# A change to a kernel

A Trainium2 kernel in raw Bass. Each change is traced through the code before it is run; then its result is given, and at the end why.

## The inputs

From the reference program:

~~~python
D_MODEL = 1024
BATCH = 1
SEQ = 512
DEPTH = 2
HEAD_DIM = 64
SB_HEADS = 4
MLA_HEADS = 4
RWKV_HEADS = 8
SB_WIDTH = SB_HEADS * HEAD_DIM
MLA_WIDTH = MLA_HEADS * HEAD_DIM
RWKV_WIDTH = RWKV_HEADS * HEAD_DIM
MIX_WIDTH = SB_WIDTH + MLA_WIDTH + RWKV_WIDTH
MLA_Q_LORA = 192
MLA_KV_LORA = 128
MLA_NOPE_DIM = 64
MLA_ROPE_DIM = 32
MLA_V_DIM = HEAD_DIM
ROPE_THETA = 10000.0
RWKV_DECAY_LORA = 64
RWKV_AAA_LORA = 64
RWKV_GATE_LORA = 128
RWKV_GN_EPS = 64e-5
SB_COLS = 3 * SB_WIDTH
MLA_COLS = MLA_Q_LORA + MLA_KV_LORA + MLA_ROPE_DIM
RWKV_COLS = 3 * RWKV_WIDTH + RWKV_DECAY_LORA + RWKV_AAA_LORA + RWKV_GATE_LORA
IN_COLS = SB_COLS + MLA_COLS + RWKV_COLS
D_FF = 2816
CONV_WIDTH = 3
Q_BLOCK = 128
LN_EPS = 1e-5
RMS_EPS = 1e-6
DEEPNORM_ALPHA = (2 * DEPTH) ** 0.25
DEEPNORM_BETA = (8 * DEPTH) ** -0.25
N_MIXERS = 2
N_LAYERS_A = (DEPTH + N_MIXERS - 1) // N_MIXERS
N_LAYERS_B = DEPTH // N_MIXERS
LRU_WIDTH = D_MODEL
LRU_HEADS = 4
CONV_WIDTH_2 = 4
LRU_C = 8.0
def setup_inputs(seed=0):
    out = dict(first_inputs(seed))
    for name, value in second_inputs(seed + 1).items():
        if name != "x":
            out[name + "_2"] = value
    return out
def setup_inputs(seed=0):
    import zlib
    import numpy as np
    out = dict(_drawn_inputs(seed))
    spreads = {}
    factors = {'mla_q_norm': 8.0,
     'mla_kv_norm': 8.0,
     'rwkv_w2': 8.0,
     'rwkv_a0': 7.211,
     'rwkv_k_k': 5.611,
     'rwkv_k_a': 4.78,
     'rwkv_gn_g': 8.0,
     'rwkv_gn_b': 8.0,
     'ffn_conv_b': 8.0,
     'norm_mix_g_2': 3.414,
     'lru_b_y_2': 8.0,
     'lru_b_in_2': 5.911,
     'lru_conv_b_2': 5.516,
     'lru_b_a_2': 8.0,
     'lru_b_x_2': 8.0,
     'lru_b_out_2': 22.199,
     'norm_ffn_g_2': 3.641,
     'pool_scale_2': 4.137}
    for name, (base, spread) in spreads.items():
        noise = np.random.default_rng([zlib.crc32(name.encode()), seed]).standard_normal(out[name].shape)
        drawn = base * np.exp(spread * noise) if base else spread * noise
        out[name] = __import__('jax').numpy.asarray(drawn.astype(out[name].dtype))
    for name, factor in factors.items():
        out[name] = (out[name] * factor).astype(out[name].dtype)
    return out
~~~

## The kernel

This version passes the check below. Parts that the changes do not touch are left out, as marked.

~~~python
from contextlib import ExitStack, contextmanager
import numpy as np
import concourse.bass as bass
from concourse import mybir
F32 = mybir.dt.float32
F32R = mybir.dt.float32r
BF16 = mybir.dt.bfloat16
I32 = mybir.dt.int32
ALU = mybir.AluOpType
ACT = mybir.ActivationFunctionType
AX_X = mybir.AxisListType.X
P = 128
S = 512
D = 1024
KT = D // P
CHUNK = KT * P
BLOCKS = S // P
DEPTH = 2
HD = 64
# ... lines 20 to 31 left out
C_MLA, C_SB, C_WAG = 0, 3, 9
C_UP, C_LORA = 11, 14
# ... lines 34 to 36 left out
C_WO = 26
C_FFN = []
# ... lines 39 to 57 left out
    def chunk(self, s, i=0):
        return self.pair0 * 2 + s + i * 2
    def landed(self, s, i=0):
        return (self.pair0 + s // 2 + i + 1) * 16
    def use(self, s, i=0):
        return self.bank(s, s % 2) + i
    def bank(self, s, parity):
        return self.use0[parity] + uses_before(s, parity, self.special, self.both)
def place1(layer):
    return Place(layer * (LC // 2), [layer * USES1[0], layer * USES1[1]], SPECIAL1,
                 BOTH1)
# ... lines 69 to 77 left out
    at, out = 0, {}
# ... lines 79 to 81 left out
    return out, at
# ... lines 83 to 89 stand in the diff
    c = np.zeros((P, NVC), np.float32)
    i, j = np.arange(P)[:, None], np.arange(P)[None, :]
    same = (i // HD) == (j // HD)
    def put(name, a, n=0):
        c[:, VC[name] + n:VC[name] + n + a.shape[1]] = a
    put("ident", (i == j))
    put("alpha", np.float32(ALPHA) * (i == j))
    put("neg_sb", np.where(j >= i, NEG, 0.0))
# ... lines 98 to 103 stand in the diff
    put("tri_incl", r <= t)
    put("upper_half", r < 32)
    put("lower_half", r >= 32)
# ... lines 107 to 124 left out
POOL_LOW = (1, 3, 5)
# ... lines 126 to 133 stand in the diff
def sums_before(k):
    return 2 + sum(SUMS[:k])
def sq_sums_before(k):
    return sum(SQ_SUMS[:k])
# ... lines 138 to 140 left out
def lows_before(k, turned=False):
    shared = len(POOL_LOW) * min(k, 3)
    return highs_before(k, turned) - shared
# ... lines 144 to 147 left out
def deferred_before(k):
    return sum(1 for d in DEFERRED if d < k)
# ... lines 150 to 154 left out
    def __init__(self, eng, sem, apart=None):
        self.eng, self.sem, self.base, self.n, self.apart = eng, sem, 0, 0, apart
# ... lines 157 to 159 left out
        wait = self.apart or type(self.eng).wait_ge
# ... lines 161 to 169 left out
def build(nc, x_in, stream, mod_stream, vecs1, vecs2, consts, bands, c_rows, out):
    ctx = ExitStack()
    with ctx:
# ... lines 173 to 175 left out
        def at(name, shape, offset, dt=F32):
            size = 4 * int(np.prod(shape[1:]))
            assert offset + size <= limit, (name, offset, size, limit)
            return nc.alloc_sbuf_tensor_at(name, shape, dt, offset=offset)
# ... lines 180 to 190 left out
        raw = sb("raw", [P, 2, CHUNK])
        wh = sb("wh", [P, 2, KT, P], F32R)
        wl = sb("wl", [P, 2, KT, P], F32R)
# ... lines 194 to 200 left out
        small = sb("small", [P, 16, 8])
        stat = sb("stat", [P, 4, 8])
        cc = sb("cc", [P, 4, 8])
        vcol = sb("vcol", [P, KT, 4], F32R)
        front_at = top[0]
        top[0] += 16384
        krv_at = top[0]
# ... lines 208 to 210 left out
        norm_sum = at("norm_sum", [P, S], krv_at)
        norm_sq = at("norm_sq", [P, S], krv_at + 2048)
        sq = at("sq", [P, 2, S], krv_at + 4096)
        nt = at("nt", [P, 2, S], krv_at + 12288)
        mean_t = at("mean_t", [P, S], krv_at + 8192)
# ... lines 216 to 221 stand in the diff
        r0 = top[0]
# ... lines 223 to 261 left out
        bl = rg("bl", [P, 2, 4, S])
# ... lines 263 to 279 left out
        lkT = rg("lkT", [P, 4, S])
# ... lines 281 to 289 left out
        pb = at("pb", [P, 2, 8, HD], decay_at)
# ... lines 291 to 297 left out
        hf = rg("hf", [P, 2, S])
        ua = rg("ua", [P, S + 4])
        cv = rg("cv", [P, S])
        gel = rg("gel", [P, S])
# ... lines 302 to 322 left out
        dbank = [ctx.enter_context(nc.psum_tensor(f"dense{i}", [P, S], F32)) for i in range(2)]
        aux = [ctx.enter_context(nc.psum_tensor(f"aux{i}", [P, S], F32)) for i in range(6)]
        def sem(name):
            return ctx.enter_context(nc.semaphore(name))
        def const(name, rows=slice(0, P), n=None, off=0):
            n = n if n is not None else dict(CONSTS)[name]
            return cst[rows, VC[name] + off:VC[name] + off + n]
        def vec(name, t, rows=slice(0, P)):
            return pv[rows, bass.ds(V1[name] + t, 1)]
# ... lines 332 to 338 left out
        hi_done = sem("hi_done")
        lo_done = sem("lo_done")
        pe_chunk = sem("pe_chunk")
        pe_half, hi_half, lo_half = sem("pe_half"), sem("hi_half"), sem("lo_half")
        bank_free = [sem("bank0_read"), sem("bank1_read")]
# ... lines 344 to 348 left out
        sq_ready, sums_tile, sums_pe = sem("sq_ready"), sem("sums_tile"), sem("sums_pe")
# ... lines 350 to 355 stand in the diff
        vtok_pe, vtok_ready = sem("vtok_pe"), sem("vtok_ready")
# ... lines 357 to 373 left out
        rkk_ready, bonus_pe, hats_ready = sem("rkk_ready"), sem("bonus_pe"), sem("hats_ready")
# ... lines 375 to 382 stand in the diff
        uw_pe, u_read0, u_read1 = sem("uw_pe"), sem("uw_read0"), sem("uw_read1")
# ... lines 384 to 386 left out
        wo_pe, sq_added = sem("wo_pe"), sem("sq_added")
# ... lines 388 to 397 left out
            sem("th_ready"), sem("a2_ready"), sem("m2_ready"), sem("m_ready"), sem("h_ready"))
# ... lines 399 to 405 stand in the diff
        NU = len(UNITS)
# ... lines 407 to 426 left out
        EXP_AT = range(16, 20)
# ... lines 428 to 434 stand in the diff
            pl = place1(k // 2)
            if k % 2:
                return bank_free[m % 2], pl.use(C_FFN[2][1] + m % 2, m // 2) + 1
            return bank_free[m % 2], pl.bank(C_WO + 5 + m // 2, m % 2)
# ... lines 439 to 505 left out
        def _(pe):
            def split_product(o, w, w_rows, k_rhs, first, last):
                (slot, cols), (h, l) = w, k_rhs
                a = wh[w_rows, slot].rearrange("p k m -> p (k m)")[:, cols:cols + P]
                b = wl[w_rows, slot].rearrange("p k m -> p (k m)")[:, cols:cols + P]
                pe.matmul(o, a, h, start=first, stop=False)
                pe.matmul(o, a, l, start=False, stop=False)
                return pe.matmul(o, b, h, start=False, stop=last)
# ... lines 514 to 548 left out
            def shared_low(tile_at, pool_at):
                def wait(k):
                    if k in POOL_LOW:
                        pe.wait_ge(xl_pool, pool_at + POOL_LOW.index(k) + 1)
                    else:
                        before = sum(1 for t in POOL_LOW if t < k)
                        pe.wait_ge(xl_ready, tile_at + k - before + 1)
                return wait
            def paired(pl, s, q, tile, order, h=xh, l=xl):
# ... lines 558 to 571 left out
                for j in range(2):
                    pe.wait_ge(lo_half, 2 * q + j + 1)
                    pe.wait_ge(bank_free[j], pl.use(s + j, 1))
                    for k in range(KT):
                        if k == 4:
                            pe.wait_ge(lo_done, pl.chunk(s + j, 1) + 1)
                        m = triple(s + j, k, h, l)
                    m.then_inc(pe_chunk, 1)
            def arriving(pl, s, q, count, tile, order=range(KT), h=xh, l=xl):
                paired(pl, s, q, tile, order, h, l)
                with pe.Fori(2, count // 2) as i:
# ... lines 583 to 590 stand in the diff
                    pe.wait_ge(sums_tile, sums_before(k) + 8)
                pe.matmul(aux[4 if square else 5][:], const("ones"),
                          norm_sq[:] if square else norm_sum[:], start=True, stop=True)\
                    .then_inc(sums_pe if square else mean_pe, 1)
# ... lines 595 to 603 stand in the diff
                        if half == 0:
                            pe.wait_ge(lo_done, pl.chunk(s + j) + 1)
# ... lines 606 to 633 stand in the diff
                                          (xh[:, t, :], xl[:, t, :]), t == 0, t == KT - 1)
                        if t == 3:
                            m.then_inc(pe_half, 1)
                        if t == KT - 1:
# ... lines 638 to 644 stand in the diff
                        m = triple(s + 2 + j, t)
# ... lines 646 to 652 stand in the diff
# ... lines 653 to 935 left out
            def inverses(L, pl):
# ... lines 937 to 963 left out
# ... lines 964 to 970 stand in the diff
# ... lines 971 to 997 left out
            def scan_chunks(L, b):
# ... lines 999 to 1005 stand in the diff
# ... lines 1006 to 1014 left out
                for p in range(4):
                    for e in range(2):
                        for c in range(2):
                            r, u = HALVES[c], uw[HALVES[c], s, 2 * p + e, 0, :]
                            o = aux[4 + c][HALVES[e], p * HD:(p + 1) * HD]
                            pe.matmul(o, bl[r, 0, p, span(b, e)], u, start=p == 0, stop=False,
                                      skip_group_check=True)
# ... lines 1022 to 1029 left out
                for p in range(4):
                    for e in range(2):
                        for c in range(2):
                            r, u = HALVES[c], uw[HALVES[c], s, 2 * p + e, 0, :]
# ... lines 1034 to 1040 stand in the diff
                            r = HALVES[c]
                            o = dbank[c][HALVES[e], p * HD:(p + 1) * HD]
# ... lines 1043 to 1079 left out
            for L in range(DEPTH):
                pl = place1(L)
                behind = 0
                if L == 0:
                    paired(pl, C_MLA, L * 2, in_turn(xl_ready, 0), range(KT))
# ... lines 1085 to 1091 stand in the diff
                for s in range(C_SB + 1 + behind, C_WAG + 1):
# ... lines 1093 to 1211 left out
            def pool_mix(g):
                pe.wait_ge(z_out, 4 * g + 4)
                for e in range(2):
# ... lines 1215 to 1218 left out
                    for s in range(BLOCKS):
                        z = z_tok[:, g, s, e * P:(e + 1) * P]
                        n = P if s == BLOCKS - 1 else P + 16
                        t = pe.matmul(o[:, s * P:s * P + n], z, band[:, 2 * g + (s == 0), 0:n],
                                      start=s == 0, stop=s == BLOCKS - 1, skip_group_check=True)
                    t.then_inc(pool_pe, 1)
# ... lines 1225 to 1231 stand in the diff
            norm_sums(6)
            pool_tokens(1)
            for j in range(2):
                pe.wait_ge(bank_free[j], pl.use(C_F1 + j))
# ... lines 1236 to 1238 left out
            pe.wait_ge(z_out, 4)
# ... lines 1240 to 1260 left out
        def _(act):
# ... lines 1262 to 1282 left out
            def rest(pl, s):
                slot = s % 2
                act.wait_ge(pe_chunk, pl.chunk(s) + 1)
                act.activation(wh[:, slot, 4:8].rearrange("p k m -> p (k m)"),
                               raw[:, slot, 4 * P:8 * P], ACT.Copy).then_inc(hi_done, 1)
            def square(k, m):
# ... lines 1289 to 1295 stand in the diff
                    act.wait_ge(sums_tile, sums_before(k) + m - 1)
                act.activation(sq[:, m % 2, :], x[:, m, :], ACT.Square).then_inc(sq_ready, 1)
            def squares(pl, k, s, m, i):
                act.wait_ge(bank_free[s % 2], pl.use(s, i) + 1)
                square(k, m)
            def norm_stats(k):
                act.wait_ge(var_ready, k + 1)
# ... lines 1303 to 1317 stand in the diff
                act.activation(vcol[:, :, 1], b, ACT.Copy).then_inc(vec_hi, 1)
            def ahead_hi(k, m, gain):
# ... lines 1320 to 1328 stand in the diff
                for m in range(KT):
                    act.wait_ge(n_mul, 8 * k + m + 1)
                    if k in IN_PLACE:
                        act.wait_ge(tile_used, 8 * in_place_before(k) + m + 1)
                    act.activation(xh[:, m, :], x[:, m, :], ACT.Identity, bias=vec(b, m))\
                        .then_inc(xh_ready, 1)
# ... lines 1335 to 1341 stand in the diff
                act.wait_ge(xl_ready, lows_before(k, True) + n + 1)
                act.activation(x[:, m, :], x[:, m, :], ACT.Identity, bias=vec(b, m))\
# ... lines 1344 to 1375 left out
            def projections(L, pl):
                behind = 2 if L and 1 in DEFERRED else 0
                if behind:
# ... lines 1379 to 1384 left out
                    for j in range(2):
                        rest(pl, C_MLA + 2 + j)
# ... lines 1387 to 1393 stand in the diff
                        shift_tile(1, n, "ln2_b")
                    act.wait_ge(vecs_ready, L + 1)
                else:
                    act.wait_ge(vecs_ready, L + 1)
                    early(pl, C_MLA, L * 2)
                    for j in range(2):
                        rest(pl, C_MLA + j)
                        act.activation(cq[:, j, :], dbank[j][:], ACT.Copy).then_inc(bank_free[j], 1)
# ... lines 1402 to 1608 left out
            def scan_chunks(L):
                act.wait_ge(inv_turned, L * 2 + 1)
                halves = XT[:].rearrange("q p (n t) -> q (p n) t", t=HD)
                act.activation(halves[:, :, 0:32], xT32[:], ACT.Copy,
                               scale=const("upper_half")).then_inc(xt_ready, 1)
                act.activation(halves[:, :, 32:64], xT32[:], ACT.Copy,
# ... lines 1615 to 1621 stand in the diff
                                   aux[2 + b % 2][:, 0:256].rearrange("q (h t) -> q h t", h=8),
                                   ACT.Copy, scale=const("lower_half")).then_inc(p_read, 1)
# ... lines 1624 to 1673 left out
            for L in range(DEPTH):
# ... lines 1675 to 1699 left out
                    turned_tiles(k, "ln1_b", pl, up, q)
# ... lines 1701 to 1705 left out
                for g, tiles in enumerate(GROUPS1):
                    up, down = C_FFN[g]
                    for i in range(tiles):
# ... lines 1709 to 1716 left out
                        else:
                            done(pl, up, i)
                        act.wait_ge(gel_ready, t)
# ... lines 1720 to 1726 stand in the diff
                        else:
                            src = TURNED[0] if early_chunks else dbank[0]
# ... lines 1729 to 1744 left out
                            shift_tile(k, i - 3, "ln1_b")
# ... lines 1746 to 1765 left out
            def modulated(k, bias, behind=None):
# ... lines 1767 to 1771 left out
                for m in range(KT):
                    act.wait_ge(n_mul, n0 + m + 1)
                    if behind is not None:
                        act.wait_ge(tile_used, 8 * in_place_before(k) + m + 1)
# ... lines 1776 to 1782 stand in the diff
# ... lines 1783 to 1785 left out
                act.activation(ua[:, 3:S + 3], dbank[j][:], ACT.Identity,
                               bias=vec2("b_in", m)).then_inc(bank_free[j], 1)
# ... lines 1788 to 1889 left out
            def ffn2(c0, q, k, lay, hid0, last):
# ... lines 1891 to 1902 left out
                def group(pg, h0, first, stats, end):
                    def up(i, j, src=dbank):
                        t = h0 + i * 2 + j
                        act.wait_ge(hf_ready, t)
# ... lines 1907 to 1913 stand in the diff
# ... lines 1914 to 1956 left out
# ... lines 1957 to 1963 stand in the diff
# ... lines 1964 to 1971 left out
        def _(dve):
            chain = Chain(dve, dve_chain)
            tt, stt, ts = dve.tensor_tensor, dve.scalar_tensor_tensor, dve.tensor_scalar
            MUL, ADD, SUB = ALU.mult, ALU.add, ALU.subtract
# ... lines 1976 to 1993 left out
            def rest(pl, s):
                slot = s % 2
                dve.wait_ge(hi_done, pl.chunk(s, 1) + 1)
                tt(wl[:, slot, 4:8].rearrange("p k m -> p (k m)"), raw[:, slot, 4 * P:8 * P],
                   wh[:, slot, 4:8].rearrange("p k m -> p (k m)").bitcast(F32), SUB)\
                    .then_inc(lo_done, 1)
            def refill(pl, s, i=0, more=True):
                if more:
                    prepare(pl.chunk(s, i) + 2, s % 2)
# ... lines 2003 to 2011 left out
            def variance_tile(k):
                if k < 4:
                    dve.wait_ge(mean_ready, 2 * k + 2)
                    dve.wait_ge(sums_pe, k + 1)
                    chain(stt(var_t[:], aux[4][:], 1.0 / D, var_t[:], MUL, SUB))
                    ts(var_t[:], var_t[:], 0.0, LN_EPS, ALU.max, ADD).then_inc(var_ready, 1)
                else:
                    dve.wait_ge(sums_pe, k + 1)
                    ts(var_t[:], aux[4][:], 1.0 / D, RMS_EPS, MUL, ADD).then_inc(var_ready, 1)
# ... lines 2021 to 2029 stand in the diff
                    .then_inc(xl_ready, 1)
            def vec_split(g, b, value):
# ... lines 2032 to 2034 left out
                tt(vcol[:, :, 3], b, vcol[:, :, 1].bitcast(F32), SUB).then_inc(vec_ready, 1)
            def ahead_lo(k, m, gain):
                h, l = (xh, xl) if k in IN_PLACE else (hidh, hidl)
                dve.wait_ge(xh_ready, highs_before(k) + m + 1)
                stt(l[:, m, :], x[:, m, :], gain, h[:, m, :].bitcast(F32), MUL, SUB)\
# ... lines 2040 to 2059 stand in the diff
                elif m >= 6:
                    early_half(q + 1, m - 6)
            def turned_tiles(k, g, b, pl, s, q):
                early_half(q, 0)
                for m in range(3):
# ... lines 2065 to 2077 stand in the diff
                        centre(k, m + lead)
                    if m + 1 < KT:
                        scale(m + 1)
                    if m not in POOL_LOW:
                        dve.wait_ge(xh_ready, highs_before(k, True) + m + 1)
                        stt(xl[:, m, :], x[:, m, :], vec(b, m), xh[:, m, :].bitcast(F32), ADD, SUB)\
                            .then_inc(xl_ready, 1)
                    between(pl, s, q, m)
            def centred_tiles(k, g, b, high):
                lead = 3
                for m in range(lead):
                    centre(k, m)
                variance_tile(k)
                dve.wait_ge(rstd_ready, norms_scaled(k) + 1)
                def scale(m):
                    dve.wait_ge(centred_x, 8 * k + m + 1)
                    if m >= 2:
                        dve.wait_ge(n_aff, 8 * k + m - 1)
                        if high:
                            dve.wait_ge(xl_ready, lows_before(k) + m - 1
                                        - sum(1 for t in POOL_LOW if t < m - 1))
                    normal(m, vec(g, m), True)
                scale(0)
                for m in range(KT):
                    if m + lead < KT:
                        centre(k, m + lead)
                    if m + 1 < KT:
                        scale(m + 1)
                    if high and m not in POOL_LOW:
                        dve.wait_ge(xh_ready, highs_before(k) + m + 1)
                        shifted_low(m, vec(b, m))
# ... lines 2109 to 2342 left out
            def inverses(L):
# ... lines 2344 to 2350 stand in the diff
                    prod = outer[:, 0:n * w].rearrange("q (t j) -> q t j", j=w)
                    chain(tt(prod, mrow[:, k + 1:32, k:k + 1].to_broadcast([P, n, w]),
# ... lines 2353 to 2356 left out
                dve.transpose(xT32[:].rearrange("q n t -> q t n"), inv[:]).then_inc(inv_turned, 1)
# ... lines 2358 to 2465 left out
            for L in range(DEPTH):
# ... lines 2467 to 2475 left out
                ahead = k in DEFERRED
# ... lines 2477 to 2488 stand in the diff
                            dve.wait_ge(wo_pe, L * 8 + 4 + a + 1)
                        else:
# ... lines 2491 to 2514 stand in the diff
                        m = g * MODS + off + 2 * i + j - mod_late(L)
# ... lines 2516 to 2524 left out
                    for i in range(tiles):
# ... lines 2526 to 2548 left out
                        dve.wait_ge(pe_chunk, pl.chunk(up + 1, i) + 1)
                        dve.wait_ge(hidl_ready, t)
# ... lines 2551 to 2557 stand in the diff
                            tt(hf[:, 0, :], gel[:], src[:], MUL).then_inc(bank_free[1], 1)
# ... lines 2559 to 2780 left out
        def _(pool):
            chain = Chain(pool, pool_chain, wait_apart)
            for n, s in enumerate((mod_done, mod_done, sums_tile, sums_tile)):
                pool.memset(small[:, 14, n:n + 1], 0.0).then_inc(s, 1)
            pool.wait_ge(in_landed, 48)
            def clear_sums(k, ready, value, centred=False):
# ... lines 2787 to 2793 stand in the diff
                chain(pool.memset(norm_sq[:], 0.0))
            def low_parts(k):
                for n, m in enumerate(POOL_LOW):
# ... lines 2797 to 2802 stand in the diff
                        pool.wait_ge(*x_added(k, m))
# ... lines 2804 to 2811 stand in the diff
                    pool.wait_ge(sq_ready, 8 * k + m + 1)
                    pool.tensor_tensor(norm_sq[:], norm_sq[:], sq[:, m % 2, :], ALU.add)\
                        .then_inc(sq_added if k < 4 else sums_tile, 1)
            for L in range(DEPTH):
# ... lines 2816 to 2863 left out
# ... lines 2864 to 2871 stand in the diff
                for b in range(BLOCKS):
                    pool.wait_ge(prep_read, L * 36 + 8 + 2 * b + 2)
# ... lines 2874 to 2884 stand in the diff
# ... lines 2885 to 2975 left out
    at = 0
# ... lines 2977 to 3024 left out
~~~

## The check

Each version is built for the chip and then run in the instruction-level simulator with its race detector on. The run must end, and the outputs must be finite and agree with the reference within bounds. A version can fail by a data race, a semaphore race, a deadlock, NaN or inf, wrong values, a read of memory that it has not written, or a refusal by the build. The simulator fills memory that was never written with NaN and refuses most reads of bytes that still belong to an earlier tile. The race detector takes semaphore waits and drains, with what follows from them, as order. Queue order serves between TensorE's matmuls and transposes, except in the row-tile case below; on another engine it does not order a compute instruction's write after an earlier compute instruction's read, whatever the distance. It also counts as data races, when nothing orders them, two engines on one PSUM bank and 32-partition quadrant, reads included; two matmuls from different row tiles of one tiling mode into one bank and quadrant; and two Pool instructions in which different Q7 cores both read or both write the same 16 partitions, the cores being counted from each operand's start partition. A wait on an engine's compute instruction covers its earlier compute instructions. Most reads of SBUF or PSUM bytes last written under another tensor's name are refused, padding included.

## Change 1, to the kernel above

~~~diff
--- before.py
+++ after.py
@@ -83,7 +83,7 @@
 V1, NV1 = columns(LAYER_VECS)
 V2, NV2 = columns(VECS2)
 CONSTS = [("ident", 128), ("alpha", 128), ("neg_sb", 128), ("neg_mla", 128), ("heads", 128), ("ones", 128),
-          ("eye2", 64), ("tri", 64), ("tri_incl", 64), ("upper_half", 1),
+          ("fold", 2), ("eye2", 64), ("tri", 64), ("tri_incl", 64), ("upper_half", 1),
           ("lower_half", 1), ("rope", S), ("chunk_mask", S)]
 VC, NVC = columns(CONSTS)
 def constants():
@@ -98,6 +98,7 @@
     put("neg_mla", np.where(j > i, NEG, 0.0))
     put("heads", same)
     put("ones", np.ones((P, P)))
+    put("fold", i % 2 == j[:, 0:2])
     r, t = i % HD, np.arange(HD)[None, :]
     put("eye2", r == t)
     put("tri", r < t)
@@ -126,8 +127,8 @@
 DEFERRED = (0, 1, 2, 5)
 IN_PLACE = (1, 5)
 WIDE = (0, 1, 2, 3, 5)
-SUMS = (8, 8, 8, 8, 7, 8, 7, 0, 7)
-SQ_SUMS = (7, 8, 7, 8)
+SUMS = (0, 8, 0, 8, 7, 8, 7, 7, 7)
+SQ_SUMS = (14, 8, 14, 8)
 STAGE_NORM = (None, 0, 1, 2, 4, None, 5, 7)
 def norms_scaled(k):
     return k - (k > 6)
@@ -216,6 +217,7 @@
         rstd_t = at("rstd_t", [P, S], krv_at + 10240)
         var_t = at("var_t", [P, S], krv_at + 16384)
         ahead_t = at("ahead_t", [P, 2, S], krv_at + 18432)
+        rows_t = at("rows_t", [P, 2 * P], krv_at + 22528)
         wag_at = top[0]
         wag = sb("wag", [P, 2, S])
         st = at("st", [P, 4, 4, HD], wag_at)
@@ -350,6 +352,7 @@
         var_ready, sd_ready, stat_ready, rstd_ready = (sem("var_ready"), sem("sd_ready"),
                                                        sem("stat_ready"), sem("rstd_ready"))
         tile_used, ahead_ready = sem("tile_used"), sem("ahead_ready")
+        rows_read, cols_pe = sem("rows_read"), sem("cols_pe")
         mean_ready, mean_pe, centred_x = sem("mean_ready"), sem("mean_pe"), sem("centred_x")
         n_mul, n_aff, xl_pool = sem("n_mul"), sem("n_aff"), sem("xl_pool")
         shift_a = sem("shift_a")
@@ -375,8 +378,9 @@
         zero_ready, prep_pe, prep_read = sem("zero_ready"), sem("prep_pe"), sem("prep_read")
         diag_upper = sem("diag_upper")
         diag_copied = sem("diag_copied")
-        lb_masked, n_masked, lk_masked = sem("lb_masked"), sem("n_masked"), sem("lk_masked")
-        eye_ready, pb_zero, inv_turned = sem("eye_ready"), sem("pb_zero"), sem("inv_turned")
+        lbk_masked, n_masked = sem("lbk_masked"), sem("n_masked")
+        cleared, inv_turned = sem("cleared"), sem("inv_turned")
+        rstd_copied = sem("rstd_copied")
         rsum_ready = sem("rsum_ready")
         xt_ready, p_pe, p_read, q_pe, q_added = (sem("xt_ready"), sem("p_pe"), sem("p_read"),
                                                  sem("q_pe"), sem("q_added"))
@@ -399,7 +403,7 @@
         gx_ready, y_add = sem("gx_ready"), sem("y_add")
         band_landed, vec_hi, vec_ready = sem("band_landed"), sem("vec_hi"), sem("vec_ready")
         zshift_pe, zshift_ready = sem("zshift_pe"), sem("zshift_ready")
-        z_pe, z_out, pool_pe, sq_pe = sem("z_pe"), sem("z_out"), sem("pool_pe"), sem("sq_pe")
+        z_pe, z_out, pool_pe = sem("z_pe"), sem("z_out"), sem("pool_pe")
         out_tile, out_done = sem("out_tile"), sem("out_done")
         UNITS = [(kind, pair, i, e) for kind in ("sb", "mla") for pair in range(2)
                  for i in range(BLOCKS) for e in range(2)]
@@ -428,7 +432,8 @@
         OUT_AT = {30: 2, 31: 0}
         OUT_ORDER = (2, 0, 1, 3)
         MODS = 24
-        AHEAD, TURNED, COLS = (aux[0], aux[1]), (aux[3], aux[4]), aux[2]
+        AHEAD, TURNED, COLS = (aux[0], aux[1]), (aux[3], dbank[1]), aux[2]
+        MEAN, RSTD = aux[5], aux[4]
         def mod_late(L):
             return 4 if 2 * L in DEFERRED else 0
         def x_added(k, m):
@@ -583,8 +588,8 @@
                     for j in range(2):
                         dense(pl, s + j, i, h, l)
             def spread(k, square):
-                if k in (0, 2) and square:
-                    pe.wait_ge(sq_added, sq_sums_before(k) + 7)
+                if k in (0, 2):
+                    pe.wait_ge(sq_added, sq_sums_before(k) + (14 if square else 13))
                 elif k < 4 and square:
                     pe.wait_ge(sq_added, sq_sums_before(k) + 8)
                 else:
@@ -595,9 +600,6 @@
             def ahead_pair(pl, s, n, k):
                 h, l = (xh, xl) if k in IN_PLACE else (hidh, hidl)
                 low0, used0 = lows_before(k), 8 * in_place_before(k)
-                mine = slice(0, 4) if k < 4 else slice(1, 4, 2)
-                ours = slice(0, 2) if k < 4 else mine
-                n_hi = 4 if k < 4 else 2
                 pe.wait_ge(vec_ready, vecs_split(k))
                 for half in range(2):
                     for j in range(2):
@@ -606,28 +608,46 @@
                         for t in range(4 * half, 4 * half + 4):
                             if j == 0:
                                 pe.wait_ge(xl_ready, low0 + t + 1)
-                            split_product(AHEAD[j][:], ((s + j) % 2, t * P), slice(0, P),
-                                          (h[:, t, :], l[:, t, :]), t == 0, t == KT - 1)
-                            m = pe.matmul(COLS[:, 8 * j:8 * j + n_hi], wh[:, (s + j) % 2, t, :],
-                                          vcol[:, t, mine], start=t == 0 and j == 0, stop=False,
-                                          skip_group_check=True)
+                            m = split_product(AHEAD[j][:], ((s + j) % 2, t * P), slice(0, P),
+                                              (h[:, t, :], l[:, t, :]), t == 0, t == KT - 1)
                             if j == 1 and k in IN_PLACE:
                                 m.then_inc(tile_used, 1)
-                            m = pe.matmul(COLS[:, 8 * j:8 * j + 2], wl[:, (s + j) % 2, t, :],
-                                          vcol[:, t, ours], start=False, stop=t == KT - 1,
-                                          skip_group_check=True)
-                        m.then_inc(pe_half if half == 0 else pe_chunk, 1)
+                        if j == 0:
+                            m.then_inc(pe_half if half == 0 else pe_chunk, 1)
                         if half == 0 and j == 0 and k < 4:
                             spread(k, False)
+                    m = vector_rows(k, half)
+                    m.then_inc(pe_half if half == 0 else pe_chunk, 1)
                     if half == 0:
                         spread(k, True)
-            def turned_pair(pl, s, n, tile):
+            def vector_rows(k, half):
+                mine = slice(0, 4) if k < 4 else slice(1, 4, 2)
+                n = 4 if k < 4 else 2
+                for t in range(4 * half, 4 * half + 4):
+                    pe.matmul(COLS[0:n, 0:2 * P], vcol[:, t, mine], wh[:, :, t, :],
+                              start=t == 0, stop=False)
+                    m = pe.matmul(COLS[0:2, 0:2 * P], vcol[:, t, mine][:, 0:2], wl[:, :, t, :],
+                                  start=False, stop=t == KT - 1)
+                return m
+            def vector_columns(k):
+                pe.wait_ge(rows_read, deferred_before(k) + 1)
+                n, ones = (4, const("fold", slice(0, 4))) if k < 4 else \
+                    (2, const("ones", slice(0, 2), 2))
+                for j in range(2):
+                    m = pe.matmul(COLS[:, 256 + 2 * j:258 + 2 * j], rows_t[0:n, P * j:P * j + P],
+                                  ones, start=j == 0, stop=True, skip_group_check=True)
+                m.then_inc(cols_pe, 1)
+            def turned_pair(pl, s, n, k, tile):
                 q = halves(n)
                 for t in range(KT):
                     tile(t)
+                    if t == 3:
+                        vector_columns(k)
                     for j in range(2):
                         if t == 0:
                             pe.wait_ge(lo_half, 2 * q + j + 1)
+                            if j == 1:
+                                pe.wait_ge(bank_free[1], pl.use(s + 1) - 1)
                         if t == 4:
                             pe.wait_ge(lo_done, pl.chunk(s + j) + 1)
                         m = split_product(TURNED[j][:], ((s + j) % 2, t * P), slice(0, P),
@@ -638,7 +658,7 @@
                             m.then_inc(pe_chunk, 1)
                 for j in range(2):
                     pe.wait_ge(lo_half, 2 * (q + 1) + j + 1)
-                    pe.wait_ge(bank_free[j], pl.use(s + j, 1) - 2)
+                    pe.wait_ge(bank_free[j], pl.use(s + j, 1) - 2 + 2 * j)
                     for t in range(KT):
                         if t == 4:
                             pe.wait_ge(lo_done, pl.chunk(s + j, 1) + 1)
@@ -646,7 +666,7 @@
                     m.then_inc(pe_chunk, 1)
             def deferred(pl, s, n, k, count, tile):
                 ahead_pair(pl, s, n, k)
-                turned_pair(pl, s + 2, n, tile)
+                turned_pair(pl, s + 2, n, k, tile)
                 with pe.Fori(3, count // 2) as i:
                     for j in range(2):
                         dense(pl, s + j, i, xh, xl)
@@ -964,7 +984,7 @@
                 for _ in range(3):
                     pe.matmul(aux[0][:], const("ident"), cst[:, 0:S], start=True, stop=True)
                 pe.wait_ge(inv_turned, L * 2 + 2)
-                pe.wait_ge(pb_zero, L + 1)
+                pe.wait_ge(cleared, 2 * L + 2)
                 product(0)
                 mix_begin(L, pl, 5, 0)
                 product(1)
@@ -999,7 +1019,7 @@
                 k, s = L * 4 + b, b % 2
                 pe.wait_ge(u_read0, k + 1)
                 pe.wait_ge(u_read1, k + 1)
-                pe.wait_ge(lb_masked, k + 1)
+                pe.wait_ge(lbk_masked, 2 * k + 1)
                 pe.wait_ge(gz_read, k * 4)
                 for p in range(4):
                     for e in range(2):
@@ -1034,7 +1054,7 @@
                             o = dbank[c][HALVES[e], p * HD:(p + 1) * HD]
                             pe.matmul(o, u, bl[r, 1, p, span(b, e)], start=p == 0, stop=False,
                                       skip_group_check=True)
-                pe.wait_ge(lk_masked, k + 1)
+                pe.wait_ge(lbk_masked, 2 * k + 2)
                 for p in range(4):
                     for e in range(2):
                         for c in range(2):
@@ -1085,7 +1105,7 @@
                 elif 1 in DEFERRED:
                     behind = 2
                     ahead_pair(pl, C_MLA, L * 2, 1)
-                    turned_pair(pl, C_MLA + 2, L * 2, shared_low(lows_before(1, True), 3))
+                    turned_pair(pl, C_MLA + 2, L * 2, 1, shared_low(lows_before(1, True), 3))
                 else:
                     paired(pl, C_MLA, L * 2, shared_low(lows_before(1), 3), range(KT))
                 latent_sums(L)
@@ -1225,7 +1245,7 @@
             def pool_sums(m):
                 pe.wait_ge(sq_ready, 8 * 7 + m + 1)
                 add(1, sq[:, m % 2, :], m == 0, m == KT - 1)\
-                    .then_inc(sums_pe if m == KT - 1 else sq_pe, 1)
+                    .then_inc(sums_pe if m == KT - 1 else sums_tile, 1)
             pool_tokens(0)
             pe.wait_ge(vec_ready, vecs_split(4))
             pool_shift(0)
@@ -1289,7 +1309,7 @@
                 if m < 2:
                     act.wait_ge(sums_pe, k)
                 elif k in (0, 2):
-                    act.wait_ge(sq_added, sq_sums_before(k) + max(1, m - 2))
+                    act.wait_ge(sq_added, sq_sums_before(k) + max(2, 2 * m - 4))
                 elif k in (1, 3):
                     act.wait_ge(sq_added, sq_sums_before(k) + m - 1)
                 else:
@@ -1303,15 +1323,20 @@
                 act.activation(stat[:, 2, 0:4], stat[:, 2, 0:4], ACT.Sqrt).then_inc(sd_ready, 1)
             def mean_stats(k):
                 act.wait_ge(mean_pe, k + 1)
-                act.activation(mean_t[:], aux[5][:], ACT.Copy, scale=1.0 / D)\
-                    .then_inc(mean_ready, 1)
-                act.activation(var_t[:], aux[5][:], ACT.Square, scale=1.0 / D)\
-                    .then_inc(mean_ready, 1)
+                act.activation(mean_t[:], MEAN[:], ACT.Copy, scale=1.0 / D).then_inc(mean_ready, 1)
+                act.wait_ge(mean_ready, 2 * k + 1)
+                act.activation(var_t[:], mean_t[:], ACT.Square).then_inc(mean_ready, 1)
             def root_stats(k):
                 act.wait_ge(var_ready, k + 1)
                 act.activation(var_t[:], var_t[:], ACT.Ln).then_inc(sd_ready, 1)
                 act.wait_ge(sd_ready, k + 1)
-                act.activation(rstd_t[:], var_t[:], ACT.Exp, scale=-0.5).then_inc(rstd_ready, 1)
+                act.activation(RSTD[:], var_t[:], ACT.Exp, scale=-0.5).then_inc(rstd_ready, 1)
+                if k == 5:
+                    act.activation(rstd_t[:], var_t[:], ACT.Exp, scale=-0.5)\
+                        .then_inc(rstd_copied, 1)
+            def rows_out(k):
+                n = 4 if k < 4 else 2
+                act.activation(rows_t[0:n, :], COLS[0:n, 0:2 * P], ACT.Copy).then_inc(rows_read, 1)
             def vec_split(g, b):
                 if g is not None:
                     act.activation(vcol[:, :, 0], g, ACT.Copy, scale=-1.0)
@@ -1320,9 +1345,11 @@
                 dst = xh if k in IN_PLACE else hidh
                 act.activation(dst[:, m, :], x[:, m, :], ACT.Copy, scale=gain)\
                     .then_inc(xh_ready, 1)
-            def between(pl, s, q, m):
+            def between(pl, s, q, m, k):
                 if m in (0, 2):
                     rest(pl, s + m // 2)
+                    if m:
+                        rows_out(k)
                 elif m >= 6:
                     early_half(pl, s + 2, q + 1, m - 6)
             def turned_tiles(k, b, pl, s, q):
@@ -1335,7 +1362,7 @@
                     if m in POOL_LOW:
                         act.activation(x[:, m, :], x[:, m, :], ACT.Identity, bias=vec(b, m))\
                             .then_inc(n_aff, 1)
-                    between(pl, s, q, m)
+                    between(pl, s, q, m, k)
             OWN_LOW = tuple(m for m in range(KT) if m not in POOL_LOW)
             def shift_tile(k, n, b):
                 m = OWN_LOW[n]
@@ -1387,7 +1414,7 @@
                     for j in range(2):
                         act.wait_ge(ahead_ready, 2 * deferred_before(1) + j + 1)
                         act.activation(cq[:, j, :], ahead_t[:, j, :], ACT.Identity,
-                                       bias=small[:, 12, 4 * j + 1:4 * j + 2])\
+                                       bias=small[:, 12, 2 * j + 1:2 * j + 2])\
                             .then_inc(bank_free[j], 1)
                     act.activation(ckv[:], TURNED[0][:], ACT.Copy).then_inc(bank_free[0], 1)
                     for n in range(len(OWN_LOW)):
@@ -1615,7 +1642,7 @@
                                scale=const("lower_half")).then_inc(xt_ready, 1)
                 for b in range(BLOCKS):
                     act.wait_ge(p_pe, L * 4 + b + 1)
-                    act.wait_ge(pb_zero, L + 1)
+                    act.wait_ge(cleared, 2 * L + 2)
                     if b >= 2:
                         act.wait_ge(q_pe, L * 4 + b - 1)
                     act.activation(pb[:, b % 2, :, 0:32],
@@ -1720,7 +1747,7 @@
                         if early_chunks and i == 0:
                             act.wait_ge(ahead_ready, 2 * deferred_before(k) + 1)
                             act.activation(cv[:], ahead_t[:, 0, :], ACT.Identity,
-                                           scale=vec("conv2", 0), bias=small[:, 12, 2:3])
+                                           scale=vec("conv2", 0), bias=small[:, 12, 4:5])
                             act.wait_ge(conv_done, t)
                             act.activation(ua[:, 2:S + 2], ahead_t[:, 0, :], ACT.Identity,
                                            bias=small[:, 12, 1:2]).then_inc(bank_free[0], 1)
@@ -1776,7 +1803,7 @@
                     act.activation(xh[:, m, :], nt[:, m % 2, :], ACT.Identity,
                                    bias=bias(m)).then_inc(xh_ready, 1)
                     if behind is not None:
-                        between(*behind, m)
+                        between(*behind, m, k)
             act.wait_ge(fold_ready, 1)
             modulated(4, lambda m: mod[:, 0, m:m + 1])
             def conv_input(i, j):
@@ -1907,7 +1934,7 @@
                         if src is ahead_t:
                             act.wait_ge(ahead_ready, 2 * deferred_before(k) + j + 1)
                             act.activation(gel[:], ahead_t[:, j, :], ACT.Relu,
-                                           bias=small[:, 12, 4 * j + 1:4 * j + 2])\
+                                           bias=small[:, 12, 2 * j + 1:2 * j + 2])\
                                 .then_inc(bank_free[j], 1)
                         else:
                             act.activation(gel[:], src[j][:], ACT.Relu)\
@@ -1957,7 +1984,7 @@
             def pool_square(m):
                 act.wait_ge(y_add, 8 + m + 1)
                 if m >= 2:
-                    act.wait_ge(sq_pe, m - 1)
+                    act.wait_ge(sums_tile, sums_before(7) + m - 1)
                 act.activation(sq[:, m % 2, :], x[:, m, :], ACT.Square).then_inc(sq_ready, 1)
             pool_shift(0)
             norm_stats(6)
@@ -2021,9 +2048,9 @@
             def centre(k, m):
                 if m == 0:
                     dve.wait_ge(mean_ready, 2 * k + 1)
-                tt(x[:, m, :], x[:, m, :], mean_t[:], SUB).then_inc(centred_x, 1)
+                stt(x[:, m, :], MEAN[:], -1.0 / D, x[:, m, :], MUL, ADD).then_inc(centred_x, 1)
             def normal(m, gain, wide):
-                stt(nt[:, m % 2, :], x[:, m, :], gain, rstd_t[:] if wide else aux[4][:], MUL, MUL)\
+                stt(nt[:, m % 2, :], x[:, m, :], gain, aux[4][:], MUL, MUL)\
                     .then_inc(n_mul, 1)
             def shifted_low(m, shift):
                 stt(xl[:, m, :], nt[:, m % 2, :], shift, xh[:, m, :].bitcast(F32), ADD, SUB)\
@@ -2040,20 +2067,19 @@
                     .then_inc(xl_ready, 1)
             def ahead_out(k, pl, s, j, also=None):
                 dve.wait_ge(pe_chunk, pl.chunk(s + j) + 1)
-                v = small[:, 12, 4 * j:4 * j + 4]
+                if j == 0:
+                    dve.wait_ge(cols_pe, deferred_before(k) + 1)
+                    chain(dve.tensor_copy(small[:, 12, 0:4], COLS[:, 256:260]))
+                    if also is not None:
+                        tt(small[:, 12, 4:5], small[:, 12, 1:2], also, MUL)
                 if k < 4:
-                    for n in range(2):
-                        t = column(v, n, 8 * j + n, 8 * j + 2 + n)
-                    chain(t)
-                    if also is not None:
-                        tt(v[:, 2:3], v[:, 1:2], also, MUL)
-                    chain(stt(ahead_t[:, j, :], mean_t[:], v[:, 0:1], AHEAD[j][:], MUL, ADD))
-                    tt(ahead_t[:, j, :], ahead_t[:, j, :], rstd_t[:], MUL).then_inc(ahead_ready, 1)
+                    chain(stt(ahead_t[:, j, :], mean_t[:], small[:, 12, 2 * j:2 * j + 1],
+                              AHEAD[j][:], MUL, ADD))
+                    tt(ahead_t[:, j, :], ahead_t[:, j, :], RSTD[:], MUL).then_inc(ahead_ready, 1)
                 else:
-                    column(v, 1, 8 * j, 8 * j + 1)
+                    if j == 0:
+                        dve.wait_ge(rstd_copied, 1)
                     tt(ahead_t[:, j, :], AHEAD[j][:], rstd_t[:], MUL).then_inc(ahead_ready, 1)
-            def column(v, n, a, b):
-                return ts(v[:, n:n + 1], COLS[:, a:a + 1], COLS[:, b:b + 1], None, ADD)
             def between(pl, s, q, m):
                 if m in (1, 3):
                     rest(pl, s + m // 2)
@@ -2065,13 +2091,13 @@
                     centre(k, m)
                 variance_tile(k)
                 early_half(q, 1)
-                lead = 5
+                lead = 6
                 for m in range(3, lead):
                     centre(k, m)
                 dve.wait_ge(rstd_ready, norms_scaled(k) + 1)
                 def scale(m):
                     dve.wait_ge(centred_x, 8 * k + m + 1)
-                    stt(x[:, m, :], x[:, m, :], vec(g, m), rstd_t[:], MUL, MUL).then_inc(n_mul, 1)
+                    stt(x[:, m, :], x[:, m, :], vec(g, m), RSTD[:], MUL, MUL).then_inc(n_mul, 1)
                 scale(0)
                 for m in range(KT):
                     if m + lead < KT:
@@ -2344,7 +2370,7 @@
                 flat = "q a b -> q (a b)"
                 dve.wait_ge(diag_copied, L * 4 + 4)
                 chain(dve.transpose(mrow[:].rearrange(flat), diag[:].rearrange(flat)))
-                dve.wait_ge(eye_ready, L + 1)
+                dve.wait_ge(cleared, 2 * L + 1)
                 chain(dve.tensor_copy(inv[:, 1:32, 0:1], mrow[:, 1:32, 0:1]))
                 for k in range(1, 31):
                     n, w = 31 - k, k + 1
@@ -2477,12 +2503,18 @@
                 if ahead:
                     vec_split(pv[:, V1["ln1_g"]:V1["ln1_g"] + 8],
                               pv[:, V1["ln1_b"]:V1["ln1_b"] + 8], vecs_split(k))
+                def tile_sum(m):
+                    if m > 1:
+                        dve.wait_ge(sq_added, sq_sums_before(k) + 2 * m - 3)
+                    dve.wait_ge(*x_added(k, m))
+                    tt(norm_sum[:] if m == KT - 1 else aux[3][:], x[:, m, :],
+                       x[:, 0, :] if m == 1 else aux[3][:], ADD).then_inc(sq_added, 1)
                 def square_sum(m):
                     dve.wait_ge(sq_ready, 8 * k + m + 1)
                     if m > 1:
-                        dve.wait_ge(sq_added, sq_sums_before(k) + m - 1)
-                    tt(norm_sq[:], sq[:, 0, :] if m == 1 else norm_sq[:], sq[:, m % 2, :], ADD)\
-                        .then_inc(sq_added, 1)
+                        dve.wait_ge(sq_added, sq_sums_before(k) + 2 * m - 2)
+                    tt(norm_sq[:] if m == KT - 1 else aux[4][:], sq[:, m % 2, :],
+                       sq[:, 0, :] if m == 1 else aux[4][:], ADD).then_inc(sq_added, 1)
                 for a in range(4):
                     for e in range(2):
                         if e == 0:
@@ -2491,24 +2523,19 @@
                             dve.wait_ge(pe_chunk, pl.chunk(C_WO + 4 + a) + 1)
                         m = 2 * a + e
                         tt(x[:, m, :], x[:, m, :], dbank[e][:], ADD).then_inc(bank_free[e], 1)
-                        if e and (ahead or a < 3):
-                            refill(pl, C_WO + 4 + a)
                         if m >= 2:
                             square_sum(m - 1)
-                        if ahead and m:
+                        if m:
+                            tile_sum(m)
                             ahead_lo(k, m - 1, vec("ln1_g", m - 1))
                 square_sum(KT - 1)
-                if ahead:
-                    up = C_FFN[0][0]
-                    ahead_lo(k, KT - 1, vec("ln1_g", KT - 1))
-                    turned_tiles(k, "ln1_g", "ln1_b", pl, up, q)
-                    ahead_out(k, pl, up, 0, vec("conv2", 0))
-                    for j in range(2):
-                        rest(pl, up + 2 + j)
-                    ahead_out(k, pl, up, 1)
-                else:
-                    refill(pl, C_WO + 7)
-                    centred_tiles(k, "ln1_g", "ln1_b", True)
+                up = C_FFN[0][0]
+                ahead_lo(k, KT - 1, vec("ln1_g", KT - 1))
+                turned_tiles(k, "ln1_g", "ln1_b", pl, up, q)
+                ahead_out(k, pl, up, 0, vec("conv2", 0))
+                for j in range(2):
+                    rest(pl, up + 2 + j)
+                ahead_out(k, pl, up, 1)
                 for g, tiles in enumerate(GROUPS1):
                     up, down = C_FFN[g]
                     def mod_product(off, i, j):
@@ -2551,7 +2578,7 @@
                         dve.wait_ge(gel_ready, t + 1)
                         if early_chunks and i == 0:
                             dve.wait_ge(ahead_ready, 2 * deferred_before(k) + 2)
-                            stt(hf[:, 0, :], ahead_t[:, 1, :], small[:, 12, 5:6], gel[:], ADD, MUL)\
+                            stt(hf[:, 0, :], ahead_t[:, 1, :], small[:, 12, 3:4], gel[:], ADD, MUL)\
                                 .then_inc(bank_free[1], 1)
                         else:
                             src = TURNED[1] if early_chunks else dbank[1]
@@ -2787,7 +2814,6 @@
                 pool.wait_ge(sums_pe, k)
                 wait_apart(pool, ready, value)
                 if k in (0, 2):
-                    chain(pool.memset(norm_sum[:], 0.0))
                     return
                 if centred:
                     pool.memset(norm_sum[:], 0.0)
@@ -2797,6 +2823,12 @@
                     pool.wait_ge(n_aff, 8 * k + (n if k in DEFERRED else m) + 1)
                     pool.tensor_tensor(xl[:, m, :], x[:, m, :], xh[:, m, :].bitcast(F32),
                                        ALU.subtract).then_inc(xl_pool, 1)
+            def low_weights(n, slot):
+                pool.wait_ge(hi_done, n + 1)
+                pool.wait_ge(lo_done, n)
+                pool.tensor_tensor(wl[:, slot].rearrange("p k m -> p (k m)"), raw[:, slot, :],
+                                   wh[:, slot].rearrange("p k m -> p (k m)").bitcast(F32),
+                                   ALU.subtract).then_inc(lo_done, 1)
             def sum_tiles(k):
                 for m in range(SUMS[k]):
                     if k < 4:
@@ -2804,8 +2836,6 @@
                         pool.wait_ge(sums_tile, sums_before(k) + m)
                         pool.tensor_tensor(norm_sum[:], norm_sum[:], x[:, m, :], ALU.add)\
                             .then_inc(sums_tile, 1)
-                        if k in (0, 2):
-                            continue
                         pool.wait_ge(sq_added, sq_sums_before(k) + m)
                     else:
                         pool.wait_ge(sums_tile, sums_before(k) + m)
@@ -2864,8 +2894,8 @@
                 wait_apart(pool, mixl_ready, L * 8 + 4)
                 chain(pool.memset(inv[:], 0.0))
                 pool.memset(inv[:].rearrange("q a b -> q (a b)")[:, 0:1024:33], 1.0)\
-                    .then_inc(eye_ready, 1)
-                pool.memset(pb[:], 0.0).then_inc(pb_zero, 1)
+                    .then_inc(cleared, 1)
+                pool.memset(pb[:], 0.0).then_inc(cleared, 1)
                 def masked(t, b, name, ready):
                     v = t[:, :, block_at(b)].rearrange("q p (n t) -> q p n t", n=2)
                     pool.tensor_tensor(v, v, mask(name), ALU.mult).then_inc(ready, 1)
@@ -2874,11 +2904,13 @@
                     masked(nT, b, "tri", n_masked)
                 wait_apart(pool, inv_turned, L * 2 + 1)
                 for b in range(BLOCKS):
-                    masked(bl[:, 1], b, "tri_incl", lb_masked)
-                    masked(lkT, b, "tri_incl", lk_masked)
+                    masked(bl[:, 1], b, "tri_incl", lbk_masked)
+                    masked(lkT, b, "tri_incl", lbk_masked)
                 clear_sums(L * 2, mixl_ready, L * 8 + 8, True)
                 pool.memset(ua[:, 0:3], 0.0).then_inc(ua_zero, 1)
-                sum_tiles(L * 2)
+                for a in range(4):
+                    n = place1(L).chunk(C_WO + 6 + a)
+                    low_weights(n, a % 2)
                 low_parts(L * 2)
                 clear_sums(L * 2 + 1, n_aff, L * 16 + 8, True)
                 sum_tiles(L * 2 + 1)
~~~

### Trace

1. Hunks in order.
 - CONSTS gains "fold" [P,2]. SUMS and SQ_SUMS are re-counted.
 - `rows_t` is placed at krv_at+22528 (1024 bytes). Semaphores rows_read, cols_pe, lbk_masked, cleared, rstd_copied come in; lb_masked, lk_masked, eye_ready, pb_zero, sq_pe go.
 - TURNED[1] moves from aux[4] to dbank[1]; MEAN=aux[5], RSTD=aux[4].
 - PE: `spread` thresholds; `ahead_pair` loses its per-j COLS matmuls for `vector_rows` and `vector_columns`; `turned_pair` has new bank_free waits; lbk_masked and cleared waits; pool_sums increments sums_tile.
 - ACT: square waits, mean_stats, root_stats into PSUM, rows_out, moved columns of `small[:, 12]`.
 - DVE: centre, normal and scale read PSUM; ahead_out reads COLS[:,256:260]; lead 5 to 6; tile_sum and square_sum accumulate in aux[3] and aux[4].
 - Pool: sums for k=0,2 go; low_weights does wl for four chunks.

2. Fold and columns. `put("fold", i % 2 == j[:, 0:2])` gives ones at even rows in column 0 and odd rows in column 1. For k<4, rows 0,1 hold hi·(wh+wl) for gain and bias, rows 2,3 hold lo·wh; folding 0+2 and 1+3 gives (gain, bias) per j in columns 2j, 2j+1. For k=5, ones over rows 0,1 give the bias in both. Readers use 2j+1 and 1, 3, with the conv2 product at 4. The values agree.

3. tile_sum and square_sum for k=0. Increments on sq_added: tile_sum(1)=1, square_sum(1)=2, tile_sum(2)=3, ..., square_sum(6)=12, tile_sum(7)=13, square_sum(7)=14. tile_sum(m) waits 2m-3, which is tile_sum(m-1); square_sum(m) waits 2m-2, which is square_sum(m-1). The square of m=4 waits 4, the reader of sq[:,0] written at m=2; m=3 waits 2, square_sum(1). `spread` waits 13 and 14, after norm_sum and norm_sq are complete. Each instruction has one PSUM input. This closes. Earlier users of aux[3] and aux[4] in the mixers stand partly in left-out lines.

4. sums_tile. SUMS[0] and SUMS[2] are 0 and sum_tiles is gone there. SUMS[7]=7 matches PE's m=0..6; pool_square(2) waits sums_before(7)+1, the first of them, and pool_sums follows norm_sums(6). Counts close.

5. lbk_masked gives 2k+1 for bl and 2k+2 for lkT, eight per layer; cleared gives 2L+1 for inv, 2L+2 for pb. The waits name those numbers. Semaphores: three new and three fewer through merging and removal, so the number is unchanged.

6. MEAN and RSTD. ACT reads aux[5] and raises mean_ready to 2k+1; DVE's `centre` waits for 2k+1, and ACT's second instruction now reads mean_t, so ACT and DVE do not meet on aux[5]. aux[4]: DVE's variance read precedes var_ready, then ACT writes RSTD, then DVE waits rstd_ready. For k=5, rstd_t gets its own copy and ahead_out waits rstd_copied. Closed.

7. lead 6: does centre(5) overwrite x[5] before ahead_lo(5) has read it? For k=0, variance_tile waits sums_pe, which follows PE's wait for sq_added 14; square_sum(7) is issued after ahead_lo(6), and a wait covers earlier instructions. Closed.

8. low_weights. Pool waits hi_done n+1 and lo_done n, for n = chunk(C_WO+6..C_WO+9), the chunks DVE's refill prepared. The next DVE `rest` on lo_done waits hi_done, behind pe_chunk of ahead j=0, and PE had waited lo_done for both ahead chunks in half 0. Increments stay ordered.

9. dbank[1] as TURNED[1]. With U = use(up+1), the wait is use(s+1)-1 = U, all real uses of the bank. The next dense j=1 waits use(s+1,1) = U+2, ahead and turned readers both. For k=1 the reader of chunk 3 is in left-out lines, so whether it depends on latent_sums is not shown.

10. ahead_pair, the weights' lifetime. Half 1, j=0: tiles t=4..7 run from slot (s+0)%2, then `if j == 0: m.then_inc(pe_half if half == 0 else pe_chunk, 1)`. With chunk(up)=c, pe_chunk becomes c+1 here. Next j=1 runs its four tiles, and only then `m = vector_rows(k, half)`, whose matmuls read `wh[:, :, t, :]` and `wl[:, :, t, :]` for t=4..7. The second `:` takes both slots, so slot 0 is read after its chunk was reported finished.

11. Who writes slot 0 on that report? ACT's `rest(pl, s)`: `act.wait_ge(pe_chunk, pl.chunk(s) + 1)`, then it writes `wh[:, slot, 4:8]`. `between` calls rest(pl, s) at m=0 with s=up, so the wait is c+1, met by j=0's increment. DVE's `rest` then waits hi_done and writes `wl[:, slot, 4:8]`. Both are bytes that vector_rows(k, 1) reads.

12. Is there another order? Before m=0 ACT waits n_mul, hence DVE's scale(0), rstd_ready, var_ready, and sums_pe from `spread(k, True)`. That spread is issued at the end of half 0, before half 1 begins. A wait on early_half's second part would reach at most vector_rows(k, 0). tile_used for k in IN_PLACE sits on split products, ahead of the rows. `rows_out` and `rest(s+1)` at m=2 do follow pe_chunk c+2, which vector_rows(k,1) raises, but they come after rest(s). No printed wait orders rest(s)'s write behind vector_rows(k,1)'s read.

13. In the old code the COLS matmul for slot j stood inside the j loop, before the increment, so pe_chunk c+1 covered it. Half 0 has the same form: pe_half is raised after j=0 while vector_rows(k,0) reads slot 0's first four tiles later; early_half's wait is left out, but its counting by q and j points the same way. The race detector goes by order, so timing does not hide it.

14. Remaining places. `vector_rows` drops skip_group_check while writing COLS[0:4] and COLS[0:2] in one group; the printed lines do not show how the check treats that. rows_t is written [0:n] by ACT and read [0:n] by PE after rows_read, and COLS columns 256:260 follow the same wait, so ACT's bank read precedes PE's write.

15. Weighing: the unordered overwrite of wh and wl slot 0 in rest(s) against vector_rows(k,1) exists on every schedule, first at k=0. A complaint on the accumulation group, or a deadlock on the new dbank[1] wait, is possible but not shown. The forecast is a data race in SBUF on wh (then wl).

Verdict before the run: it fails with a data race (chance of passing: 10 in 100).

### Result

The version failed with a data race.

~~~text
RaceCondition: Single-core race (core 0)
READ(wh_54) without proper synchronization with prior op WRITE(wh_54) which is Activation instruction #336, but this READ is only synchronized with Activation instructions through #333.
Prior Instruction I-9741 : ACT Activation wait:S[pe_half]>=3 out=[dt.float32r@wh_54_set:[[2048, 128], [1, 512]]] in=[dt.float32@raw_53_set:[[2048, 128], [1, 512]], 0, 1, 0] func=ActivationFunctionType.Copy  update:S[hi_half]++1
Current Instruction I-2769 :  PE Matmult out=[dt.float32@aux2_set:[[512, 4], [1, 256]]] in=[dt.float32r@wh_54_set:[[2048, 128], [1024, 2], [1, 128]], dt.float32r@vcol_65_set:[[32, 128], [1, 4]]] start_tensor_calc=True stop_tensor_calc=False tile_size=(128, 32) tile_position=(0, 0) 
~~~

## Trying a fix

Steps 10, 11 and 13 found it; the message shows the half-0 case. Activation #336 refills `wh` at pe_half>=3, while the matmul into aux2[0:4, 0:256] reads both slots at t=0. Rows must be read per slot, each before its own report.

~~~diff
--- before.py
+++ after.py
@@ -613,20 +613,19 @@
                             if j == 1 and k in IN_PLACE:
                                 m.then_inc(tile_used, 1)
-                        if j == 0:
-                            m.then_inc(pe_half if half == 0 else pe_chunk, 1)
+                        m = vector_rows(k, half, j, (s + j) % 2)
+                        m.then_inc(pe_half if half == 0 else pe_chunk, 1)
                         if half == 0 and j == 0 and k < 4:
                             spread(k, False)
-                    m = vector_rows(k, half)
-                    m.then_inc(pe_half if half == 0 else pe_chunk, 1)
                     if half == 0:
                         spread(k, True)
-            def vector_rows(k, half):
+            def vector_rows(k, half, j, slot):
                 mine = slice(0, 4) if k < 4 else slice(1, 4, 2)
                 n = 4 if k < 4 else 2
                 for t in range(4 * half, 4 * half + 4):
-                    pe.matmul(COLS[0:n, 0:2 * P], vcol[:, t, mine], wh[:, :, t, :],
-                              start=t == 0, stop=False)
-                    m = pe.matmul(COLS[0:2, 0:2 * P], vcol[:, t, mine][:, 0:2], wl[:, :, t, :],
-                                  start=False, stop=t == KT - 1)
+                    pe.matmul(COLS[0:n, P * j:P * j + P], vcol[:, t, mine], wh[:, slot, t, :],
+                              start=t == 0 and j == 0, stop=False, skip_group_check=True)
+                    m = pe.matmul(COLS[0:2, P * j:P * j + P], vcol[:, t, mine][:, 0:2],
+                                  wl[:, slot, t, :], start=False, stop=t == KT - 1,
+                                  skip_group_check=True)
                 return m
             def vector_columns(k):
~~~

Each pe_half and pe_chunk increment now follows every read of its own slot, and the four increments of a pair keep their order and count. Only j=0, t=0 sets `start`, so the second 128 columns find clear bits and half 1 accumulates in both ranges. `rows_out` still waits for the second pe_chunk. The main risk is a hidden fault in the new PSUM sums, `low_weights` or the krv area, whose surroundings are partly left out. Chance of passing: 66 in 100.

The patched version passed the check.

The run confirms that row products read per slot, ahead of that slot's increment, close the reported pair and leave no other fault the check finds; the patched version was not run on a chip. The statement before the run that each increment follows every read of its own slot holds in full only for `pe_chunk`: `pe_half` follows the reads of the slot's first four tiles, and half 1 reads the other four later. The printed refill behind `pe_half` writes only those first four. The patch cures the fault and adds no wait. It gives up the one matmul over both slots: each 256-column product becomes two of 128. The PSUM sums, `low_weights` and the krv area passed with it, but no run tested them alone.

## Why change 1 failed

The deciding rule comes from the message and the code: the write that refills part of a slot must be ordered behind the last reader of those bytes, and a wait on a PE instruction covers only that one and earlier ones. Here the release was the only printed order, so it had to rise behind that reader. Before the change the column products of slot j preceded its increment.

A chip could be harmed: the overview page of the Trainium skill calls unsynchronised access to the same memory a real hazard, and the rows could be built from the next chunk's weights. Wrong values on a chip: not run.

The trace in hindsight. Step 10 decided it, and step 13 extended it to half 0, the site in the message. Step 15 put its weight on another site, `rest(s)` against `vector_rows(k, 1)`, which the printed lines do leave unordered; PE issues the reported read earlier. Step 3 is false in "Each instruction has one PSUM input": at m=1 both sums have none. Step 13 on `early_half`, step 8 on refill and step 9 on bank uses lean on left-out lines. The build accepted the row group doubted in step 14; the reported matmul is its first. The patched version orders the half-1 site by the same edit; its detection in the failing version was not run.

To carry over. When a change moves matmuls that read a weight slot behind the increment releasing that slot, check that each release follows the last reader of the bytes it frees, or that the refilling write waits for that reader in another way, for every half and with slices such as `wh[:, :, t, :]` that span both slots.
